# A change to a kernel

A Trainium2 kernel in raw Bass. Each change is traced through the code before it is run; then its result is given, and at the end why.

## The inputs

From the reference program:

~~~python
D_MODEL = 1024
BATCH = 1
SEQ = 128
DEPTH = 2
DEC_BATCH = 1
DEC_SEQ = 256
PAST_LEN = 128
GRID_W = 64
N_A_LAYERS = (DEPTH + 1) // 2
N_C_LAYERS = DEPTH // 2
MIX_W = D_MODEL
A_W = MIX_W // 2
HD_A = 64
H_A = A_W // HD_A
W_LORA = 64
A_LORA = 64
G_LORA = 128
A_COLS = 3 * A_W + 2 * W_LORA + 2 * A_LORA + G_LORA
B_W = MIX_W - A_W
H_B = 4
GD_B = B_W // H_B
CHUNK = 128
AB_COLS = A_COLS + 2 * B_W
CONV_W = 31
CONV_HALF = CONV_W // 2
N_KEYS = 128
N_EXPERTS = N_KEYS * N_KEYS
PEER_HEADS = 8
PEER_TOPK = 16
D_QUERY = 256
D_HALF = D_QUERY // 2
PEER_BLOCK = 128
EPS = 1e-6
LN_EPS = 1e-5
GN_EPS = 64e-5
kernel_name = 'hybrid_rwkv7_gmlp_conformer_peer_dit_step'
~~~

The reference program's inputs, by name, type and shape:

~~~text
x_prompt: float32 [1, 128, 1024]
x_sample: float32 [1, 256, 1024]
state_rwkv: float32 [1, 1, 2, 8, 64, 64]
c: float32 [1, 1024]
c_ctx: float32 [1024]
w_mod: float32 [2, 1024, 6144]
b_mod: float32 [2, 6144]
norm1: float32 [2, 1024]
norm2: float32 [2, 1024]
norm_f: float32 [1024]
w_in_ab: float32 [1, 1024, 2944]
mu_a: float32 [1, 1920]
w0: float32 [1, 2, 512]
w2: float32 [1, 2, 64, 512]
a0: float32 [1, 2, 512]
a2: float32 [1, 2, 64, 512]
g2: float32 [1, 128, 512]
k_k: float32 [1, 512]
k_a: float32 [1, 512]
r_k: float32 [1, 512]
lnx_g: float32 [1, 512]
lnx_b: float32 [1, 512]
lnv_g: float32 [1, 512]
lnv_b: float32 [1, 512]
w_s: float32 [1, 4, 128, 128]
b_s: float32 [1, 4, 128]
w_out_ab: float32 [1, 1024, 1024]
w_pw1: float32 [1, 1024, 2048]
b_pw1: float32 [1, 2048]
conv_k: float32 [1, 31, 1024]
conv_b: float32 [1, 1024]
lnc_g: float32 [1, 1024]
lnc_b: float32 [1, 1024]
w_pw2: float32 [1, 1024, 1024]
b_pw2: float32 [1, 1024]
w_query: float32 [2, 1024, 2048]
sub_keys: float32 [2, 2, 128, 128]
expert_u: float32 [2, 16384, 1024]
expert_v: float32 [2, 16384, 1024]
~~~

## The kernel

This version passes the check below. Parts that the changes do not touch are left out, as marked.

~~~python
from contextlib import ExitStack
import numpy as np
import concourse.bass as bass
from concourse import mybir
P = 128
D = 1024
DC = D // P
T_CTX, T_LAT = 128, 256
T = T_CTX + T_LAT
GROUPS = ((0, T_CTX), (T_CTX, T))
A_W = 512
HEAD = 64
NP_ = A_W // P
A_CH = 15
IN_CH = 23
CHUNK = 64
NCH = T // CHUNK
TS = T + 1
LAT0 = T_CTX + 1
CONV_W, HALO = 31, 15
ROW = 64
NROW = T // ROW
ROWP = ROW + 2 * HALO
DVE_TAPS = 24
PE_TAPS = CONV_W - DVE_TAPS
TAP_ROUND = 4
NK = 128
RING = 4
SPLIT = 4
IN_SPLIT = 3
QT = 4
JQ = NK // QT
TL = T_LAT
GRP = TL // JQ
SEQ_TILES = 16 + NK * 2
SLOTS = 128
GRING = 5
ALU = mybir.AluOpType
ACT = mybir.ActivationFunctionType
AX = mybir.AxisListType.X
# ... lines 41 to 44 left out
GATE_UP = 2.0 ** 14
U32 = mybir.dt.uint32
EPS, LN_EPS, GN_EPS = 1e-6, 1e-5, 64e-5
TQ = T // 4
DECAY = float(np.exp(-0.5))
LOWEST = -3.4e38
SMALL = [
# ... lines 52 to 55 left out
MIXER = [
# ... lines 57 to 62 left out
def offsets(entries):
    at, out = 0, {}
    for name, n in entries:
        out[name] = (at, n)
        at += n
    return out, at
SM, NSMALL = offsets(SMALL)
MX, NMIXER = offsets(MIXER)
HEAD_T = 2 * DC
STREAM = [("in", IN_CH)] + [("mod%d" % _k, DC) for _k in range(2, 10)] + [
    ("out", 8), ("peer0", SEQ_TILES), ("pw1", 16), ("mod10", DC), ("mod11", DC), ("pw2", 8), ("peer1", SEQ_TILES)]
POS, _at = {}, 0
for _part, _n in STREAM:
    POS[_part] = _at
    _at += _n
N_DENSE0 = POS["peer0"]
N_DENSE = POS["peer1"] - SEQ_TILES
T_Q0, T_PW1, T_Q1 = HEAD_T + N_DENSE0, HEAD_T + N_DENSE0 + 16, HEAD_T + N_DENSE + 16
EARLY = 2
def dense(n):
    return n + 1 - (SEQ_TILES if n >= POS["pw1"] else 0)
U_START = JQ + JQ // 2
START = [("q", j) for j in range(16)] + [("u", j) for j in range(U_START)]
N_START = len(START)
ROUTED = N_START - 3
class Phase:
    def __init__(self, first, bodies, what, kind, gates, uq, u0, vq, gq, rows):
        self.first, self.bodies, self.what, self.kind, self.gates = first, bodies, what, kind, gates
        self.uq, self.u0, self.vq, self.gq, self.rows = uq, u0, vq, gq, rows
        self.n_u, self.n_v, self.n_g = what.count("u"), what.count("v"), sum(gates)
PHASES = (
    Phase(64, 4, "uuuu", "NNNN", (2, 2, 2, 2), 1, 16, None, 0, (1, 2, 1, 2)),
    Phase(80, 16, "vuvu", "DDND", (0, 1, 0, 1), 2, 0, 0, 1, (1, 1, 2, 1)),
    Phase(144, 16, "vuvu", "DDND", (0, 1, 0, 1), 3, 0, 1, 2, (1, 1, 2, 1)),
    Phase(208, 8, "vvvv", "DDND", (1, 1, 1, 1), None, 0, 2, 3, (1, 1, 1, 1)),
    Phase(240, 8, "vvvv", "DDND", (0, 0, 0, 0), None, 0, 3, None, (1, 1, 2, 1)),
)
KIND = "P" * N_START + "".join(p.kind * p.bodies for p in PHASES)
N_U = NK
N_ROWS = 2 * SLOTS
FIRST_DOTS = 104
assert len(KIND) == SEQ_TILES and sum(sum(p.rows) * p.bodies for p in PHASES) == N_ROWS
RESTS = {k: KIND.count(k) for k in "PDN"}
ROUNDS = RESTS["P"] + RESTS["D"]
def upto(kinds, e):
    return sum(KIND[:e + 1].count(k) for k in kinds)
def place_free(e):
    return e + 1 if e >= 0 and KIND[e] == "N" else e - 2.5
LOAD_ORDER = sorted(range(SEQ_TILES), key=lambda e: place_free(e - RING))
def split_v(p):
    return [k for k in range(4) if p.what[k] == "v" and p.kind[k] != "N"]
def whole_v(p):
    return [k for k in range(4) if p.what[k] == "v" and p.kind[k] == "N"]
SPLIT_V, WHOLE_V = [], []
N_SPLIT_V = N_WHOLE_V = 0
for _p in PHASES:
    SPLIT_V.append(N_SPLIT_V)
    WHOLE_V.append(N_WHOLE_V)
    N_SPLIT_V += _p.bodies * len(split_v(_p))
    N_WHOLE_V += _p.bodies * len(whole_v(_p))
def val(i, a, b):
    return i * a + b
class Steps:
    def __init__(self, eng, sem):
        self.eng, self.sem, self.n = eng, sem, 0
    def mark(self, ins):
        self.n += 1
        ins.then_inc(self.sem, 1)
    def settle(self):
        self.eng.wait_ge(self.sem, self.n)
    def link(self, ins):
        self.mark(ins)
        self.settle()
def tcol(c):
    return c * CHUNK + (1 if c * CHUNK >= T_CTX else 0)
SEG = ((0, 0, T_CTX), (T_CTX, LAT0, T_LAT))
SCAN = (
    ((("lat", 2), ("ctx", 0)), (("lat", 3), ("ctx", 1)), (("lat", 4),), (("lat", 5),)),
    ((("lat", 5), ("ctx", 1)), (("lat", 4), ("ctx", 0)), (("lat", 3),), (("lat", 2),)),
)
MOD_COL = 448
PARTS = ((0, 0), (0, 1), (1, 0))
LEVELS = (2, 4, 8, 16, 32)
def pair_jobs(d):
    jobs = [("LT", "V"), ("LAK", "V"), ("MRB", "V"), ("MRK", "V")]
    if d == 0:
        jobs.append(("VTOK", "A"))
    jobs.append(("D0", "V"))
    for n in LEVELS:
        jobs.append(("F%d" % n, "A"))
        jobs.append(("GT%d" % n, "V"))
        if n != LEVELS[-1]:
            jobs.append(("TR%d" % n, "A"))
    jobs += [("BTOK", "A"), ("KTOK", "A")]
    return [(name, g, e) for name, e in jobs for g in range(3)]
def scan_jobs(d):
    out = []
    for s in range(4):
        out += [("X", s, "A"), ("U", s, "A"), ("S", s, "V"), ("Y", s, "V")]
    return out
RW_JOBS = []
for _d in range(2):
    RW_JOBS += [(_d,) + j for j in pair_jobs(_d)] + [(_d,) + j for j in scan_jobs(_d)]
RW_AT = {j[:3]: i for i, j in enumerate(RW_JOBS)}
RW_BANKS = 7
MOD_STEP, MOD_EVAC, MOD_TURN, MOD_ADD = {}, {}, {}, {}
# ... lines 169 to 174 left out
RW_EV = []
_c = {"A": 0, "V": 0}
for _j in RW_JOBS:
    _c[_j[3]] += 1
    RW_EV.append((_j[3], _c[_j[3]]))
def build_trunk(nc, x_t, small_d, mixer_d, w_tiles, e_u, e_v, u_rows, v_rows, y_t, s_new):
    ctx = ExitStack()
    with ctx:
        def sb(name, cols, dt=F32):
            return ctx.enter_context(nc.sbuf_tensor(name, [P, cols], dt))
        def sem(name):
            return ctx.enter_context(nc.semaphore(name))
        x_sb = sb("x_sb", DC * T)
        x3 = x_sb[:, :].rearrange("p (c t) -> p c t", t=T)
        ring = sb("ring", RING * D)
        small = sb("small", NSMALL)
        modv = sb("modv", 192)
# ... lines 192 to 194 left out
        IN_AT = 20032
        MROW = D
        ARENA = 44096 - NMIXER - DC * T - 4
        with ExitStack() as mixers:
            h_sb = mixers.enter_context(nc.sbuf_tensor("h_sb", [P, DC * T + 4], F32))
            smallm = mixers.enter_context(nc.sbuf_tensor("smallm", [P, NMIXER], F32))
            arena = mixers.enter_context(nc.sbuf_tensor("arena", [P, ARENA], F32))
        with ExitStack() as parts:
            parts.enter_context(nc.sbuf_tensor("before_parts", [P, DC * T + 4 + NMIXER + IN_AT], F32))
            in_split = parts.enter_context(nc.sbuf_tensor("in_split", [P, IN_SPLIT * 2 * D], F32R))
            in_h = parts.enter_context(nc.sbuf_tensor("in_h", [P, 2 * DC * T], F32R))
        assert IN_AT + IN_SPLIT * 2 * D + 2 * DC * T <= ARENA - MROW
        in_hp = in_h[:, :].rearrange("p (x c t) -> p x c t", x=2, t=T)
        h3 = h_sb[:, 0:DC * T].rearrange("p (c t) -> p c t", t=T)
        split = sb("split", SPLIT * 2 * D, F32R)
        with ExitStack() as parts:
            h_plain = parts.enter_context(nc.sbuf_tensor("h_plain", [P, 2 * DC * T], F32))
        h_parts = sb("h_parts", 2 * DC * T, F32R)
        hp4 = h_parts[:, :].rearrange("p (x c t) -> p x c t", x=2, t=T)
        h_lat = h_plain[:, :].rearrange("p (x c t) -> p x c t", x=2, t=T)[:, :, :, 0:T_CTX]
        coef_parts = sb("coef_parts", 3 * 2 * TL, F32R)
        cp4 = coef_parts[:, :].rearrange("p (s x t) -> p s x t", s=3, t=TL)
        coef_whole = sb("coef_whole", 2 * TL)
        routes_t = sb("routes_t", 4 * TL, F16)
        gate_t = sb("gate_t", 4 * TL, F16)
        hot_i = sb("hot_i", 2 * GRP * P, F16)
        hot_j = sb("hot_j", GRP * JQ, F16)
        hot_g = sb("hot_g", 2 * GRP * 2 * JQ, F16)
        QW = JQ * TL
# ... lines 224 to 230 left out
        halves = [ctx.enter_context(nc.psum_tensor("banks%d" % i, [P, 4 * 512], F32)) for i in range(2)]
        bank = [halves[i // 4][:, i % 4 * 512:i % 4 * 512 + 512] for i in range(8)]
        spread_ln, spread = (a[:, :].rearrange("p (g t) -> p g t", g=4)[:, :, 0:TQ] for a in halves)
        def quarters(a):
            return a.rearrange("p (g t) -> p g t", g=4)
        def sm(name, a=0, b=None):
            buf, at = (small, SM) if name in SM else (smallm, MX)
            o, n = at[name]
            return buf[:, o + a:o + (n if b is None else b)]
        def ar(o, n):
            assert o + n <= ARENA, (o, n)
            return arena[:, o:o + n]
# ... lines 243 to 247 left out
        s_small = sem("small_landed")
        w_land = [sem("w_landed%d" % i) for i in range(RING)]
        dense_used = sem("dense_tile_used")
        tile_used = sem("split_tile_used")
# ... lines 252 to 345 left out
        gelu_done = sem("gelu_done")
# ... lines 347 to 354 left out
        ZP = o
        zp = ar(o, A_CH * (TS + 2)).rearrange("p (c t) -> p c t", t=TS + 2)
        GM = ZP + A_CH * (TS + 2)
# ... lines 358 to 366 left out
        def take(n):
            nonlocal o
            r = ar(o, n)
            o += n
            return r
        def c4(a):
            return a.rearrange("p (c t) -> p c t", t=TS)
# ... lines 374 to 388 left out
        gq = bt_
# ... lines 390 to 392 left out
        CO = DC * NROW * ROWP
# ... lines 394 to 401 left out
        buf4 = gated[:, :].rearrange("p (w j t) -> p w j t", w=2, t=TL)
        def pairs(ap):
            return ap.rearrange("p t (c u) -> p t c u", u=2)
# ... lines 405 to 411 left out
        def row_slot(g):
            return rows[:, g % GRING * D:(g % GRING + 1) * D]
# ... lines 414 to 420 left out
        def take(n):
            nonlocal o
            r = picks[:, o:o + n]
            o += n
            assert o <= 4632 + 9 * P
            return r
# ... lines 427 to 451 left out
        def head_tile(i):
            if i < 4:
                return smallm[:, i * D:(i + 1) * D]
            if i < 7:
                return h_sb[:, (i - 4) * D:(i - 3) * D]
            if i == 7:
                return ar(3072 + 2 * T, D)
            return ar(ZP + A_CH * (TS + 2) + (i - 8) * D, D)
        assert ZP + A_CH * (TS + 2) + DC * D <= IN_AT
        def mod_bank(k):
            return bank[2 + k if k < 2 else 7 if k < 10 else (5, 2)[k - 10]]
        def pw2_bank(m):
            return bank[(4, 5, 6, 0, 1, 2, 3, 4)[m]]
        def half_bank(p):
            return bank[4 + p if p < 3 else 0]
        def spread_bank(g):
            return bank[4 + g if g < 3 else 3]
        def norm_bufs(which):
            return ((sq3, h3, root, rstd), (psq, ph, proot, prstd), (fsq, ph, proot, prstd))[which]
        def row(a, m):
            return a[:, m, :].rearrange("p (r t) -> p r t", t=ROW)
# ... lines 473 to 475 left out
            def put(n, src, free, count):
                if free is not None:
                    sp.wait_ge(free, count)
                sl = n % RING
                sp.dma_start(ring[:, sl * D:(sl + 1) * D], src).then_inc(w_land[sl], 16)
            def tile_free(l, e):
                if KIND[e] == "P":
                    return lo_pool, RESTS["P"] * l + upto("P", e)
                if KIND[e] == "D":
                    return lo_dve, RESTS["D"] * l + upto("D", e)
                return tile_used, SEQ_TILES * l + e + 1 + SPLIT
            def load(n, src):
                m = n - RING
                if m < 0:
                    put(n, src, None, 0)
                elif m < N_DENSE0:
                    put(n, src, dense_used, dense(m))
                elif m < POS["pw1"]:
                    put(n, src, *tile_free(0, m - N_DENSE0))
                elif m < POS["peer1"]:
                    put(n, src, dense_used, dense(m))
                else:
                    put(n, src, *tile_free(1, m - POS["peer1"]))
# ... lines 499 to 538 left out
        def _(pool):
# ... lines 540 to 546 left out
            def rests(l):
                n0, e0 = POS["peer%d" % l], SEQ_TILES * l
                def rest(e):
                    r, p_ = (n0 + e) % RING, (e0 + e) % SPLIT
                    pool.wait_ge(hi_ready, ROUNDS * l + upto("PD", e))
                    pool.tensor_tensor(split[:, (2 * p_ + 1) * D:(2 * p_ + 2) * D], ring[:, r * D:(r + 1) * D],
                                       split[:, 2 * p_ * D:(2 * p_ + 1) * D].bitcast(F32), ALU.subtract)\
                        .then_inc(lo_pool, 1)
                def fetch(g):
                    n = N_ROWS * l + g
                    if n >= GRING:
                        pool.wait_ge(row_used, n - GRING + 1)
                    s, table = g % SLOTS, u_rows if g < SLOTS else v_rows
                    pool.indirect_dma_start(row_slot(n), None, table,
                                            bass.IndirectOffsetOnAxis(ap=row_at[:, s:s + 1], axis=0))\
                        .then_inc(row_land[n % GRING], 16)
# ... lines 563 to 594 left out
        def _(act):
            st = Steps(act, a_step)
            norm_n = [0]
            def mod_evac(k):
                if k < 2:
                    act.wait_ge(head_rows, k + 1)
                else:
                    act.wait_ge(dense_used, dense(POS["mod%d" % k] + 7))
                    act.wait_ge(row_mm, k - 1)
                act.activation(mrow[:, (k % 2) * 512:(k % 2 + 1) * 512], mod_bank(k)[:, :], ACT.Copy)\
                   .then_inc(row_ready, 1)
            def round_tile(l, e, it=None):
                n = POS["peer%d" % l] + e
                r, p_ = n % RING, (SEQ_TILES * l + e) % SPLIT
                i = 0 if it is None else it
                act.wait_ge(w_land[r], val(i, 16, 16 * (n // RING + 1)))
                act.wait_ge(tile_used, val(i, 4, SEQ_TILES * l + e + 1))
                act.activation(split[:, 2 * p_ * D:(2 * p_ + 1) * D], ring[:, r * D:(r + 1) * D], ACT.Copy)\
                   .then_inc(hi_ready, 1)
            def in_round(m):
                n = POS["in"] + m
                act.wait_ge(w_land[n % RING], 16 * (n // RING + 1))
                o = m % IN_SPLIT * 2 * D
                act.activation(in_split[:, o:o + D], ring[:, n % RING * D:(n % RING + 1) * D], ACT.Copy)\
                   .then_inc(in_hi, 1)
            def norm_act(l, which, ready=None, count=None):
# ... lines 621 to 633 left out
                if which < 2:
# ... lines 635 to 637 left out
                    act.wait_ge(mod_ready, 2 * l + which + 1)
                    if which == 1 and l == 0:
                        act.wait_ge(s_out, 32)
                    if which == 1:
                        for e in range(EARLY):
                            round_tile(l, e)
                    for c in range(DC):
# ... lines 645 to 652 left out
                        if which == 1:
                            act.wait_ge(h_ready, DC * (2 * l + 1) + c + 1)
                            act.activation(hp4[:, 0, c], ph[:, c], ACT.Copy).then_inc(hi_h, 1)
            act.sem_inc(gelu_done, 2)
            act.wait_ge(s_small, 16)
            act.activation(silc, silc, ACT.Silu).then_inc(silc_ready, 1)
# ... lines 659 to 690 left out
            for d in range(2):
# ... lines 692 to 710 left out
                for j, (dd, name, g, e) in enumerate(RW_JOBS):
                    if j in MOD_EVAC and dd == d:
                        mod_evac(MOD_EVAC[j])
                    if dd != d or e != "A":
# ... lines 715 to 738 left out
            act.wait_ge(st_in, 5)
            act.activation(gq, gy, ACT.Square).then_inc(act_ready, 1)
            for p in range(4):
                act.wait_ge(st_mm, 12 + p + 1)
                act.activation(gmean[:, p, :], bank[4 + p][:, 0:TS], ACT.Sqrt, bias=epsb[:, 2:3]).then_inc(st_rt, 1)
            norm_act(0, 1, res_done, lambda c: c + 1)
            def peer_act(l):
                E0, U0, M0 = SEQ_TILES * l, N_U * l, NK * l
                for e in range(EARLY, SPLIT):
                    round_tile(l, e)
                for e, (kind, j) in enumerate(START):
                    act.wait_ge(tile_used, E0 + e + 1 + SPLIT)
                    if kind == "q":
                        if j >= 2:
                            act.wait_ge(s_mm, 16 * l + j - 1)
                        act.activation(q_sb[:, j % 2, :], bank[j % 2][:, 0:T], ACT.Copy).then_inc(q_evac, 1)
                    else:
                        act.activation(buf4[:, j // JQ, j % JQ, :], bank[(6, 5)[j % 2]][:, 0:TL], ACT.Gelu)\
                           .then_inc(gelu_done, 1)
                    if KIND[e + SPLIT] != "N":
                        round_tile(l, e + SPLIT)
                    if e == 16:
                        for b in range(2):
# ... lines 762 to 768 left out
                    if 1 <= e <= 16:
                        scores(l, e - 1)
                    if e == N_START - 8:
                        act.wait_ge(cand_max, l + 1)
                        act.activation(ge, ge, ACT.Exp).then_inc(e_ready, 1)
                    if e == ROUTED:
                        for k in range(3):
                            act.wait_ge(route_t, 3 * l + k + 1)
                            act.activation(routeT[:, k] if k < 2 else gateT[:, 0],
                                           bank[2 + k][:, 0:TL].unsqueeze(2).to_broadcast([P, TL, 2]), ACT.Copy)\
                               .then_inc(route_e, 1)
                def dots_gelu(n, a, b):
                    act.wait_ge(row_used, N_ROWS * l + b)
                    act.activation(dots[:, a:b], dots[:, a:b], ACT.Gelu).then_inc(dots_act, 1)
                for at, stage in enumerate(PHASES):
                    own, whole = split_v(stage), whole_v(stage)
                    after = PHASES[at + 1].kind if at + 1 < len(PHASES) else None
                    def coef_hi(i, k):
                        j = val(i, stage.n_v, stage.what[:k].count("v"))
                        act.activation(cp4[:, own.index(k), 0, :],
                                       buf4[:, stage.vq % 2, bass.ds(j, 1), :].rearrange("p o t -> p (o t)"),
                                       ACT.Copy).then_inc(chi, 1)
                    def coef_copy(i, k):
                        j = val(i, stage.n_v, stage.what[:k].count("v"))
                        sl = whole.index(k)
                        act.activation(coef_whole[:, sl * TL:(sl + 1) * TL],
                                       buf4[:, stage.vq % 2, bass.ds(j, 1), :].rearrange("p o t -> p (o t)"),
                                       ACT.Copy).then_inc(cwhole, 1)
                    def body(i, last):
                        n = 0
                        for k in range(4):
                            e = stage.first + k
                            act.wait_ge(tile_used, val(i, 4, E0 + e + 1 + SPLIT))
                            if k in own and not last:
                                coef_hi(i + 1, k)
                            if k in whole and not last:
                                coef_copy(i + 1, k)
                            target = after if last else stage.kind
                            if target is not None and target[k] != "N":
                                round_tile(l, e + SPLIT, it=i)
                            if stage.what[k] == "u":
                                act.activation(buf4[:, stage.uq % 2, bass.ds(val(i, stage.n_u, stage.u0 + n), 1), :]
                                               .rearrange("p o t -> p (o t)"), bank[(6, 5)[n % 2]][:, 0:TL], ACT.Gelu)\
                                   .then_inc(gelu_done, 1)
                                n += 1
                    if stage.vq is not None:
                        act.wait_ge(mult_done, M0 + (stage.vq + 1) * JQ + 2)
                        for k in own:
                            coef_hi(0, k)
                        for k in whole:
                            coef_copy(0, k)
                    if stage.vq == 1:
                        dots_gelu(0, 0, FIRST_DOTS)
                    if stage.vq == 2:
                        dots_gelu(1, FIRST_DOTS, SLOTS)
                    with act.Fori(0, stage.bodies - 1) as it:
                        body(it, False)
                    body(stage.bodies - 1, True)
                for b in range(2):
                    for hf in range(2):
                        act.activation(otok[:, b, hf * 512:(hf + 1) * 512], bank[2 * b + hf][:, :], ACT.Copy)\
                           .then_inc(out_evac, 1)
            def scores(l, j):
                act.wait_ge(s_mm, 16 * l + j + 1)
                if 16 * l + j >= 2:
                    act.wait_ge(s_free, 16 * l + j - 1)
                act.activation(sc_sb[:, j % 2, :, :], bank[2 + j % 2][:, 0:T].rearrange("p (b k) -> p b k", k=P),
                               ACT.Copy).then_inc(s_evac, 1)
            peer_act(0)
            norm_act(1, 0, out_used, lambda c: 2 * c + 2)
            for m in range(8):
                act.wait_ge(dense_used, dense(POS["pw1"] + 2 * m + 1))
                act.activation(glug[:, m % 2, :], bank[2 * (m % 2) + 1][:, 0:T], ACT.Sigmoid,
                               bias=sm("b_pw1", 8 + m, 9 + m)).then_inc(glu_g, 1)
                act.wait_ge(glu_done, m + 1)
                act.activation(zc[:, m, 0, HALO + ROW:ROWP], zc[:, m, 1, HALO:2 * HALO], ACT.Copy)\
                   .then_inc(halo_done, 1)
                act.activation(zc[:, m, 1, 0:HALO], zc[:, m, 0, ROW:HALO + ROW], ACT.Copy).then_inc(halo_done, 1)
# ... lines 847 to 873 left out
        def _(pe):
            norm_n = [0]
            def landed(n):
                pe.wait_ge(w_land[n % RING], 16 * (n // RING + 1))
            def wt(n, c):
                o = (n % RING) * D + c * P
                return ring[:, o:o + P]
            def norm_pe(which=0):
                sq3 = norm_bufs(which)[0]
                u = norm_n[0]
                norm_n[0] += 1
                for c in range(DC):
                    pe.wait_ge(sq_ready, DC * u + c + 1)
                    for g in range(4):
                        mm = pe.matmul(bank[0][32 * g:32 * g + 32, 0:TQ], sm("mean_d", 0, 32),
                                       sq3[:, c, TQ * g:TQ * g + TQ], start=(c == 0), stop=(c == DC - 1),
                                       skip_group_check=True)
                mm.then_inc(ss_ready, 1)
            def norm_spread(which=0):
                rstd = norm_bufs(which)[3]
                u = norm_n[0]
                pe.wait_ge(rs_ready, u)
                for g in range(4):
                    mm = pe.matmul(bank[4 + g][:, 0:TQ], sm("mean_d")[32 * g:32 * g + 32],
                                   rstd[32 * g:32 * g + 32, 0:TQ], start=True, stop=True)
                mm.then_inc(rs_spread, 1)
            def linear(n, out, rhs, ready=None, before=0):
                landed(n)
                for c in range(DC):
                    if ready is not None:
                        pe.wait_ge(ready, before + c + 1)
                    mm = pe.matmul(out, wt(n, c), rhs[c], start=(c == 0), stop=(c == DC - 1))
                mm.then_inc(dense_used, 1)
            hs = [h3[:, c, :] for c in range(DC)]
            pe.sem_inc(tok_mm, 2)
            pe.sem_inc(tile_used, SPLIT)
            pe.wait_ge(silc_ready, 1)
            def mod_step(k, q):
# ... lines 912 to 920 left out
                for c in (2 * q, 2 * q + 1):
                    n = POS["mod%d" % k] + c
                    for hf in range(2):
                        o = (n % RING) * D + hf * 512
                        g = 32 * (hf + 2 * (c % 2))
                        mm = pe.matmul(mod_bank(k)[g:g + 2, :], sil3[:, c, :], ring[:, o:o + 512],
                                       start=False, stop=True, skip_group_check=True)
                    mm.then_inc(dense_used, 1)
            def mod_rows(k):
                for q in range(4):
                    mod_step(k, q)
            def head_mod_rows(k):
                pe.matmul(mod_bank(k)[:, :], nil[:, 0:P], nil.unsqueeze(1).to_broadcast([P, 2, 2 * P]),
                          start=True, stop=True)
                for c in range(DC):
                    if c % 2 == 0:
                        pe.wait_ge(head_land[(DC * k + c) // 2], 32)
                    for hf in range(2):
                        g = 32 * (hf + 2 * (c % 2))
                        mm = pe.matmul(mod_bank(k)[g:g + 2, :], sil3[:, c, :],
                                       head_tile(DC * k + c)[:, hf * 512:(hf + 1) * 512],
                                       start=False, stop=True, skip_group_check=True)
                mm.then_inc(head_rows, 1)
            def mod_turn(k):
                pe.wait_ge(row_ready, k + 1)
                if k >= 1:
                    pe.wait_ge(mod_added, k)
                for c in range(8):
                    o = MOD_COL + 2 * c
                    r, hf = (k % 2) * 512 + c % 4 * P, c // 4
                    mm = pe.matmul(bank[7][:, o:o + 2], mrow[:, r:r + P], sm("sel", 2 * hf, 2 * hf + 2),
                                   start=True, stop=True)
                mm.then_inc(row_mm, 1)
# ... lines 954 to 959 left out
            for m in range(IN_CH):
# ... lines 961 to 963 left out
                for c in range(DC):
                    if m == 0:
                        pe.wait_ge(in_h_lo, c + 1)
                    for x, y in PARTS:
                        o = (m % IN_SPLIT * 2 + x) * D + c * P
                        mm = pe.matmul(bank[m % 4][:, 0:T], in_split[:, o:o + P], in_hp[:, y, c, :],
                                       start=(c == 0 and x == 0 and y == 0), stop=(c == DC - 1 and x == 1))
                mm.then_inc(dense_used, 1)
            pe.wait_ge(z_evac, IN_CH)
# ... lines 973 to 1017 left out
            def H(hp):
                return slice(hp * 64, hp * 64 + 64)
# ... lines 1020 to 1060 left out
                    def unit(a, w, hp):
                        return a[H(hp), g * 512 + w * 64:g * 512 + w * 64 + 64]
                    def tok(a, w, hp):
                        c0 = tcol(2 * g + w // 4)
                        return a[H(hp), w % 4, c0:c0 + 64]
# ... lines 1066 to 1079 left out
                                    def un(a):
                                        return a[hh, g3 * 512 + w * 64:g3 * 512 + w * 64 + 64]
# ... lines 1082 to 1178 left out
            def peer_pe(l):
                E0, U0, M0, N0 = SEQ_TILES * l, N_U * l, NK * l, POS["peer%d" % l]
                def part(e, x, a, b):
                    o = (2 * ((E0 + e) % SPLIT) + x) * D
                    return split[:, o + a:o + b]
                def rest_ready(e, kind, i=0):
                    done, n = (lo_pool, RESTS["P"]) if KIND[e] == "P" else (lo_dve, RESTS["D"])
                    pe.wait_ge(done, val(i, kind.count(KIND[e]), n * l + upto(KIND[e], e)))
                def product(e, out, chunks, t0=0):
                    for c in chunks:
                        for x, y in PARTS:
                            mm = pe.matmul(out, part(e, x, c * P, (c + 1) * P), hp4[:, y, c, t0:],
                                           start=(c == 0 and x == 0 and y == 0), stop=(c == DC - 1 and x == 1))
                    return mm
                def whole_product(e, out):
                    r = (N0 + e) % RING * D
                    for c in range(DC):
                        mm = pe.matmul(out, ring[:, r + c * P:r + (c + 1) * P], h_lat[:, :, c, :],
                                       start=(c == 0), stop=(c == DC - 1))
                    return mm
                def score(j):
                    c = j % 2
                    pe.wait_ge(q_evac, 16 * l + j + 1)
                    if 16 * l + j >= 2:
                        pe.wait_ge(s_evac, 16 * l + j - 1)
                    for b in range(3):
                        mm = pe.matmul(bank[2 + j % 2][:, b * P:(b + 1) * P], q_sb[:, j % 2, b * P:(b + 1) * P],
                                       sm("sk", (2 * l + c) * P, (2 * l + c + 1) * P), start=True, stop=True)
                    mm.then_inc(s_mm, 1)
                for e, (kind, j) in enumerate(START):
# ... lines 1209 to 1224 left out
                    else:
                        pe.wait_ge(gelu_done, U0 + j + 1)
                        product(e, bank[(6, 5)[j % 2]][:, 0:TL], range(DC), T_CTX).then_inc(tile_used, 1)
                    if 1 <= e <= 16:
                        score(e - 1)
# ... lines 1230 to 1235 left out
                for at, stage in enumerate(PHASES):
                    own, whole = split_v(stage), whole_v(stage)
                    def tokens(i, s):
                        g = M0 + stage.gq * JQ + s
                        pe.wait_ge(mult_done, val(i, stage.n_g, g + 1))
                        pe.wait_ge(oh_ready, val(i, 2 * stage.n_g, 2 * (g + 1)))
                        for x in range(GRP):
                            for y in range(2):
                                mm = pe.matmul(bank[(7, 4)[s % 2]][:, x * JQ:(x + 1) * JQ], oh_i[:, s % 2, x, :],
                                               oh_g[:, s % 2, x, y, :], start=(y == 0), stop=(y == 1))
                        mm.then_inc(tok_mm, 1)
                    def values(e, sl):
                        for b in range(2):
                            for hf in range(2):
                                for x, y in PARTS:
                                    mm = pe.matmul(bank[2 * b + hf][:, :], cp4[:, sl, x, b * P:(b + 1) * P],
                                                   part(e, y, hf * 512, (hf + 1) * 512), start=False, stop=True,
                                                   skip_group_check=True)
                        mm.then_inc(tile_used, 1)
                    def whole_values(e, sl):
                        r = (N0 + e) % RING * D
                        for b in range(2):
                            for hf in range(2):
                                mm = pe.matmul(bank[2 * b + hf][:, :], coef_whole[:, sl * TL + b * P:sl * TL + (b + 1) * P],
                                               ring[:, r + hf * 512:r + (hf + 1) * 512],
                                               start=False, stop=True, skip_group_check=True)
                        mm.then_inc(tile_used, 1)
                    def body(i):
                        n = s = 0
                        for k in range(4):
# ... lines 1266 to 1269 left out
                            if stage.what[k] == "u":
                                pe.wait_ge(gelu_done, val(i, stage.n_u, U0 + stage.uq * JQ + stage.u0 + n + 1))
                                out = bank[(6, 5)[n % 2]][:, 0:TL]
                                if stage.kind[k] == "N":
                                    pe.wait_ge(w_land[(N0 + e) % RING], val(i, 16, 16 * ((N0 + e) // RING + 1)))
                                    whole_product(e, out).then_inc(tile_used, 1)
                                else:
# ... lines 1277 to 1279 left out
                            elif k in own:
                                rest_ready(e, stage.kind, i)
                                pe.wait_ge(clo, val(i, len(own), N_SPLIT_V * l + SPLIT_V[at] + own.index(k) + 1))
                                values(e, own.index(k))
                            else:
                                pe.wait_ge(w_land[(N0 + e) % RING], val(i, 16, 16 * ((N0 + e) // RING + 1)))
                                pe.wait_ge(cwhole, val(i, len(whole), N_WHOLE_V * l + WHOLE_V[at] + whole.index(k) + 1))
                                whole_values(e, whole.index(k))
                    if at == 0:
# ... lines 1289 to 1310 left out
            def mean(c):
                pe.wait_ge(conv_done, c + 1)
                return pe.matmul(bank[4][:, 0:T], sm("mean_d"), acc[:, c, :], start=(c == 0), stop=(c == DC - 1))
            def taps(m):
                pe.wait_ge(halo_done, 2 * m + 2)
                pe.wait_ge(diag_ready, PE_TAPS * (m + 1))
                if m >= 2:
                    pe.wait_ge(conv_done, m - 1)
                for w in range(PE_TAPS):
                    t = DVE_TAPS + w
                    mm = pe.matmul(bank[6 + m % 2][:, 0:T].rearrange("p (r t) -> p r t", t=ROW), diag[:, m, w, :],
                                   zc[:, m, :, t:t + ROW], start=(w == 0), stop=(w == PE_TAPS - 1))
                mm.then_inc(tap_mm, 1)
# ... lines 1324 to 1372 left out
        def _(dve):
# ... lines 1374 to 1378 left out
            def bc(ap, shape):
                return ap.to_broadcast(shape)
            def norm_inverse(which):
                root, rstd = norm_bufs(which)[2:]
                norm_n[0] += 1
                dve.wait_ge(rt_ready, norm_n[0])
                dve.reciprocal(rstd[:, 0:TQ], root[:, 0:TQ]).then_inc(rs_ready, 1)
# ... lines 1386 to 1502 left out
                def band(lev):
                    o = (d * 6 + lev) * 64
                    return sm("bands", o, o + 64).unsqueeze(1).to_broadcast([P, 8, 64])
# ... lines 1506 to 1513 left out
                    def grp(a):
                        return a[:, g * 512:(g + 1) * 512].rearrange("p (w t) -> p w t", t=64)
# ... lines 1516 to 1583 left out
            for p in range(4):
# ... lines 1585 to 1596 left out
                ins.then_inc(mix_ready, 1)
            def residual(l, gate, c, src, done):
                for g, (a, b) in enumerate(GROUPS):
                    ins = dve.scalar_tensor_tensor(x3[:, c, a:b], src[:, a:b], mod4[:, l, gate + c, g:g + 1],
                                                   x3[:, c, a:b], ALU.mult, ALU.add)
                    if done is not None:
                        ins.then_inc(done, 1)
                return ins
# ... lines 1605 to 1609 left out
            def top16(rows, vals, idxs, tmps, free=None):
                for r, v in zip(rows, vals):
                    st.mark(dve.max(v[:, 0:8], r))
                st.settle()
                for r, v, i, t in zip(rows, vals, idxs, tmps):
# ... lines 1615 to 1617 left out
                for n, (v, t) in enumerate(zip(vals, tmps)):
                    ins = dve.max(v[:, 8:16], t)
                    if n == 0 and free is not None:
                        ins.then_inc(free, 1)
                        dve.wait_ge(free, free_n[0])
# ... lines 1623 to 1628 left out
            def peer_dve(l):
# ... lines 1630 to 1684 left out
                dve.wait_ge(route_e, 3 * l + 3)
                st.link(dve.tensor_tensor(gate_rest, bank[4][:, 0:TL], gateT[:, 0, :, 0], ALU.subtract))
                st.link(dve.tensor_copy(gateT[:, 1], gate_rest.unsqueeze(2).to_broadcast([P, TL, 2])))
                E0, M0, U0, R0 = SEQ_TILES * l, NK * l, N_U * l, N_ROWS * l
                S0 = N_SPLIT_V * l
                def hots(g):
# ... lines 1691 to 1705 left out
                    op.then_inc(oh_ready, 1)
                def gate(g):
                    q, t = g // JQ, slice(g % JQ * GRP, (g % JQ + 1) * GRP)
                    if g % JQ == 0:
                        dve.wait_ge(gelu_done, U0 + (q + 1) * JQ + 2)
                    dve.wait_ge(tok_mm, M0 + g + 3)
                    dst = buf4[:, q % 2, :, t]
                    dve.scalar_tensor_tensor(dst, bank[(7, 4)[g % 2]][:, 0:JQ * GRP].rearrange("p (t j) -> p j t", j=JQ),
                                             1.0 / GATE_UP, dst, ALU.mult, ALU.mult).then_inc(mult_done, 1)
                def rest(e):
                    r, p_ = (POS["peer%d" % l] + e) % RING, (E0 + e) % SPLIT
                    dve.wait_ge(hi_ready, ROUNDS * l + upto("PD", e))
                    dve.tensor_tensor(split[:, (2 * p_ + 1) * D:(2 * p_ + 2) * D], ring[:, r * D:(r + 1) * D],
                                      split[:, 2 * p_ * D:(2 * p_ + 1) * D].bitcast(F32), ALU.subtract)\
                       .then_inc(lo_dve, 1)
                def coef_lo(at, i, k):
                    stage = PHASES[at]
                    own = split_v(stage)
                    sl, j = own.index(k), i * stage.n_v + stage.what[:k].count("v")
                    dve.wait_ge(chi, S0 + SPLIT_V[at] + i * len(own) + sl + 1)
                    dve.tensor_tensor(cp4[:, sl, 1, :], buf4[:, stage.vq % 2, j, :], cp4[:, sl, 0, :].bitcast(F32),
                                      ALU.subtract).then_inc(clo, 1)
                def take_row(g):
                    n, s = R0 + g, g % SLOTS
                    row_ = row_slot(n)
                    dve.wait_ge(row_land[n % GRING], 16 * (n // GRING + 1))
                    if g < SLOTS:
                        dve.tensor_tensor_reduce(row_, row_, h_ctx[:, :], 1.0, 0.0, ALU.mult, ALU.add,
                                                 dots[:, s:s + 1]).then_inc(row_used, 1)
                    elif s < 2:
                        dve.tensor_scalar(row_sum[:, s], row_, row_gate[:, s:s + 1], None, ALU.mult)\
                           .then_inc(row_used, 1)
                    else:
                        dve.wait_ge(row_used, n - 1)
                        dve.scalar_tensor_tensor(row_sum[:, s % 2], row_, row_gate[:, s:s + 1], row_sum[:, s % 2],
                                                 ALU.mult, ALU.add).then_inc(row_used, 1)
                def row_coefs(n, a, b):
                    dve.wait_ge(dots_act, 2 * l + n + 1)
                    dve.scalar_tensor_tensor(row_gate[:, a:b], dots[:, a:b], 1.0 / GATE_UP, routes[:, 2, 0, a:b],
                                             ALU.mult, ALU.mult).then_inc(coef_done, 1)
                    dve.wait_ge(coef_done, 2 * l + n + 1)
                dve.wait_ge(ctx_h, 2 * l + 2)
                g = row = 0
                hots(0)
                for at, stage in enumerate(PHASES):
                    for k in split_v(stage):
                        coef_lo(at, 0, k)
                    if stage.vq == 1:
                        row_coefs(0, 0, FIRST_DOTS)
                    if stage.vq == 2:
                        row_coefs(1, FIRST_DOTS, SLOTS)
                    for i in range(stage.bodies):
                        for k in range(4):
                            e = stage.first + 4 * i + k
                            for _ in range(stage.gates[k]):
                                if g + 1 < NK:
                                    hots(g + 1)
                                if g % JQ != 0:
                                    gate(g - 1)
                                g += 1
                            if e + SPLIT < SEQ_TILES and KIND[e + SPLIT] == "D":
                                rest(e + SPLIT)
                            if k in split_v(stage) and i + 1 < stage.bodies:
                                coef_lo(at, i + 1, k)
                            if i == stage.bodies - 1 and k == 3 and stage.gq is not None:
                                gate(g - 1)
                            for _ in range(stage.rows[k]):
                                take_row(row)
                                row += 1
                dve.wait_ge(row_used, R0 + N_ROWS)
                dve.tensor_tensor(row_sum[:, 0], row_sum[:, 0], row_sum[:, 1], ALU.add).then_inc(ctx_sum, 1)
                for c in range(DC):
                    dve.wait_ge(out_t, 8 * l + c + 1)
                    residual(l, 40, c, bank[6 + c % 2], out_used)
            peer_dve(0)
            dve.wait_ge(out_used, 16)
            norm_dve(1, 0)
            dve.wait_ge(pool_init, 8)
            def conv(m, i, t):
                out = row((acc, accs)[t % 2], m)
                dve.wait_ge(conv_tap, val(i, TAP_ROUND, m * DVE_TAPS + t - 1))
                dve.scalar_tensor_tensor(out, zc[:, m, :, bass.ds(val(i, TAP_ROUND, t), ROW)],
                                         small[:, bass.ds(val(i, DC * TAP_ROUND, SM["conv_k"][0] + DC * t + m), 1)],
                                         out, ALU.mult, ALU.add).then_inc(conv_tap, 1)
            def conv_join(m):
                dve.wait_ge(tap_mm, m + 1)
                dve.wait_ge(conv_tap, DVE_TAPS * (m + 1))
                st.link(dve.tensor_tensor(acc[:, m, :], acc[:, m, :], accs[:, m, :], ALU.add))
                dve.tensor_tensor(acc[:, m, :], acc[:, m, :], bank[6 + m % 2][:, 0:T], ALU.add)\
                   .then_inc(conv_done, 1)
            for m in range(DC):
                dve.wait_ge(glu_g, m + 1)
                dve.scalar_tensor_tensor(
                    zc[:, m, :, HALO:HALO + ROW], bank[2 * (m % 2)][:, 0:T].rearrange("p (r t) -> p r t", t=ROW),
                    sm("b_pw1", m, m + 1), glug[:, m % 2, :].rearrange("p (r t) -> p r t", t=ROW),
                    ALU.add, ALU.mult).then_inc(glu_done, 1)
                if m >= 2:
                    conv_join(m - 2)
                dve.wait_ge(halo_done, 2 * m + 2)
                dve.tensor_scalar(row(acc, m), zc[:, m, :, 0:ROW], sm("conv_k", m, m + 1), sm("conv_b", m, m + 1),
                                  ALU.mult, ALU.add).then_inc(conv_tap, 1)
                dve.tensor_scalar(row(accs, m), zc[:, m, :, 1:1 + ROW], sm("conv_k", DC + m, DC + m + 1), None,
                                  ALU.mult).then_inc(conv_tap, 1)
# ... lines 1809 to 1834 left out
def _constants():
# ... lines 1836 to 1842 left out
    c["iota"] = np.tile(np.arange(P), (P, 1))
# ... lines 1844 to 1848 left out
    for d in range(2):
        lo, hi = (s, t) if d == 0 else (t, s)
        for n in (1, 2, 4, 8, 16, 32):
            bands.append((lo // (2 * n) == hi // (2 * n)) & (lo // n % 2 == 0) & (hi // n % 2 == 1))
    c["bands"] = np.concatenate(bands, 1)
    c["eye64"] = (s == t)
# ... lines 1855 to 1859 left out
    c["keep"] = np.tile(keep.reshape(1, -1), (P, 1))
# ... lines 1861 to 1865 left out
def _cols(v):
    return v.reshape(-1, P).T
def _tiles(w):
    n = w.shape[1] // P
    return w.reshape(DC, P, n, P).transpose(2, 1, 0, 3).reshape(n, P, D)
def kernel(**inputs):
# ... lines 1872 to 1911 left out
    ap = {k: nc.dram_tensor("in_" + k, v.shape, F32, kind="ExternalInput").ap() for k, v in arrays.items()}
    y_t = nc.dram_tensor("y_t", (D, T), F32, kind="ExternalOutput").ap()
    s_new = nc.dram_tensor("s_new", (2, NP_, P, HEAD), F32, kind="ExternalOutput").ap()
# ... lines 1915 to 1922 left out
~~~

## The check

Each version is built for the chip and then run in the instruction-level simulator with its race detector on. The run must end, and the outputs must be finite and agree with the reference within bounds. A version can fail by a data race, a semaphore race, a deadlock, NaN or inf, wrong values, a read of memory that it has not written, or a refusal by the build. The simulator fills memory that was never written with NaN and refuses most reads of bytes that still belong to an earlier tile.

## Change 1, to the kernel above

~~~diff
--- before.py
+++ after.py
@@ -108,6 +108,11 @@
     return sum(KIND[:e + 1].count(k) for k in kinds)
 def place_free(e):
     return e + 1 if e >= 0 and KIND[e] == "N" else e - 2.5
+RESTS_AT, _at = {e: [] for e in range(N_START, SEQ_TILES)}, 0
+for _e in range(N_START + SPLIT, SEQ_TILES):
+    if KIND[_e] == "D":
+        _at = max(_at, _e - 2 if KIND[_e - RING] == "N" else _e - SPLIT)
+        RESTS_AT[_at].append(_e)
 LOAD_ORDER = sorted(range(SEQ_TILES), key=lambda e: place_free(e - RING))
 def split_v(p):
     return [k for k in range(4) if p.what[k] == "v" and p.kind[k] != "N"]
@@ -799,6 +804,11 @@
                         for k in range(4):
                             e = stage.first + k
                             act.wait_ge(tile_used, val(i, 4, E0 + e + 1 + SPLIT))
+                            if stage.what[k] == "u":
+                                act.activation(buf4[:, stage.uq % 2, bass.ds(val(i, stage.n_u, stage.u0 + n), 1), :]
+                                               .rearrange("p o t -> p (o t)"), bank[(6, 5)[n % 2]][:, 0:TL], ACT.Gelu)\
+                                   .then_inc(gelu_done, 1)
+                                n += 1
                             if k in own and not last:
                                 coef_hi(i + 1, k)
                             if k in whole and not last:
@@ -806,11 +816,6 @@
                             target = after if last else stage.kind
                             if target is not None and target[k] != "N":
                                 round_tile(l, e + SPLIT, it=i)
-                            if stage.what[k] == "u":
-                                act.activation(buf4[:, stage.uq % 2, bass.ds(val(i, stage.n_u, stage.u0 + n), 1), :]
-                                               .rearrange("p o t -> p (o t)"), bank[(6, 5)[n % 2]][:, 0:TL], ACT.Gelu)\
-                                   .then_inc(gelu_done, 1)
-                                n += 1
                     if stage.vq is not None:
                         act.wait_ge(mult_done, M0 + (stage.vq + 1) * JQ + 2)
                         for k in own:
@@ -1763,15 +1768,15 @@
                                 if g % JQ != 0:
                                     gate(g - 1)
                                 g += 1
-                            if e + SPLIT < SEQ_TILES and KIND[e + SPLIT] == "D":
-                                rest(e + SPLIT)
-                            if k in split_v(stage) and i + 1 < stage.bodies:
-                                coef_lo(at, i + 1, k)
-                            if i == stage.bodies - 1 and k == 3 and stage.gq is not None:
-                                gate(g - 1)
                             for _ in range(stage.rows[k]):
                                 take_row(row)
                                 row += 1
+                            if i == stage.bodies - 1 and k == 3 and stage.gq is not None:
+                                gate(g - 1)
+                            if k in split_v(stage) and i + 1 < stage.bodies:
+                                coef_lo(at, i + 1, k)
+                            for x in RESTS_AT[e]:
+                                rest(x)
                 dve.wait_ge(row_used, R0 + N_ROWS)
                 dve.tensor_tensor(row_sum[:, 0], row_sum[:, 0], row_sum[:, 1], ALU.add).then_inc(ctx_sum, 1)
                 for c in range(DC):
~~~

### Trace

1. The diff in order.
 - Module level: new dict `RESTS_AT`, which maps a DVE slot to the D tiles whose `rest` runs there. It also reuses `_at`.
 - ACT `body`: the Gelu of a "u" slot (reads bank 6/5, writes `buf4`, increments `gelu_done`) moves ahead of `coef_hi`, `coef_copy` and `round_tile`.
 - DVE slot tail: was rest, `coef_lo`, closing `gate`, rows; becomes rows, closing `gate`, `coef_lo`, rests from `RESTS_AT[e]`. Touches `split`, `cp4`, `buf4`, `row_sum`, `lo_dve`, `clo`, `mult_done`, `row_used`.

2. `RESTS_AT` by hand. N_START=64; tiles 64..79 are N, then "DDND" repeats to 271.
 - Tile 80: `KIND[76]` is N, slot 78. Tile 81: slot 79. Tile 83: `KIND[79]` is N, slot 81.
 - Tile 84: `KIND[80]` is D, max(81, 80)=81. Tile 85: 81. Tile 87: 83; 88: 84; 89: 85; then always e-4, up to 271 at 267.
 - Every D tile appears once in ascending order, so `lo_dve` counts by `upto("D", e)` still name the right tile. All keys lie in 64..267. `POS` is complete before `_at` is reused.

3. Does the later rest(80) close a cycle through the loads? `LOAD_ORDER` keys give 80 (77), 84 (77.5), 81 (78), 85 (78.5), 82 (79), 83 (80), 87, 88, 89, 86 (83). Load 84 waits `lo_dve` for 80, and load 81 sits behind it on the SP queue.
 - ACT slot 77 reaches `round_tile(81)` and blocks until rest(80), now at the end of DVE slot 78.
 - DVE slot 78 has two gates; the second needs that slot's first tokens from PE. Even if tokens follow the product (the lines are partly left out), tile 78 needs the Gelu of tile 76, because `gelu_done` starts at 2. ACT issued that Gelu in slot 76.
 - Tile 79 needs Gelu 77, now issued before the blocking `round_tile(81)`. PE is thus not held at 79 by that Gelu. DVE reaches rest(80), whose `hi_ready` came from ACT slot 76. No cycle.

4. Next trips.
 - DVE slot 79: gates, rows, gate(31), rest(81). `hi_ready` for 81 follows load 81, now released. Load 85 then passes, and 82 and 83 wait `tile_used` of 78 and 79, both reachable.
 - ACT slot 79: Gelu, `round_tile(83)`, then the `mult_done` wait for gate(31), which precedes rest(81) on DVE. Then `coef_hi(0, 0)`; DVE's `coef_lo(1, 0, 0)` meets its `chi`.
 - DVE slot 80: `coef_lo(1, 1, 0)` needs ACT's `coef_hi` after tile 80 is used. Tile 80 has rest(80) and `clo`; satisfied.
 - DVE slot 81: rests 83, 84, 85 need ACT slots 79, 80, 81; the last needs only tile 81 used, whose rest was at 79. PE needs rest(83) at tile 83, later.

5. Steady state: slot 84 runs `coef_lo` then rest(88), while ACT runs `coef_hi` then `round_tile(88)`. DVE follows ACT's production order. Load 88 needs `lo_dve` of 84, done at slot 81. Load 90 stands behind 93, which needs rest(89) at slot 85, before PE needs tile 90. Phase 3 uses k=0,1,3 in the same pairing.

6. Can the earlier Gelu overwrite coefficients? Phase 1 has `uq % 2 == vq % 2 == 0`. At k=1 it writes index 2i, read by `coef_hi(i, 0)` and `coef_lo(i, 0)`. PE used `clo` for tile 80+4i, and ACT already waited for tile 81+4i. At k=3 it writes 2i+1, already copied by `coef_copy(i, 2)`. "u" slots are never v slots, so the Gelu really moves only past `round_tile`, which touches other buffers. Its `tile_used` wait still precedes the PSUM read.

7. Rows earlier, closing gate later. Rows through phase 1 total 24+80=104=FIRST_DOTS, satisfying `dots_gelu` at phase 2 before any later DVE wait. `fetch` waits only on `row_used`. The closing gate and a next-body `coef_lo` never share a slot. gate(95) at slot 207 still precedes phase 3's ACT wait.

8. Is a rest safe against the tile in its `split` slot? `hi_ready` follows ACT's `tile_used` wait, so PE has finished with the slot. The ring source cannot be reloaded before `lo_dve`. Operands and shapes are unchanged. `hots` is partly left out, but its order against the gates is untouched.

9. The riskiest change is rest(80) at slot 78, which gates load 81. It is closed by PE needing only Gelu 76 to reach tile 78. No fault is found; a pass is forecast.

Verdict before the run: it passes the check (chance of passing: 90 in 100).

### Result

The version passed the check. It also gave the right result on a Trainium2 chip.

## Why change 1 passed

A near version deadlocked:

~~~text
DeadlockException: Deadlock detected!
simulate(): machine quiescent with 41 timeline(s) still parked — deadlock:
  core 0 I-12727: parked on SemWait { wait: SyncWait { sync_type: semaphore, id: 128, ant_name: Some("coef_rest_ready"), wait_mode: sem_ge_reg, wait_value: None, wait_reg: Some("PE_tmp_12724") }, receive_overhead_ns: 29 }
  core 0 I-1768: parked on SemWait { wait: SyncWait { sync_type: semaphore, id: 142, ant_name: Some("rows_used"), wait_mode: sem_ge_imm, wait_value: Some(25), wait_reg: None }, receive_overhead_ns: 8 }
[cut]
~~~

From that version to this one:

~~~diff
--- before.py
+++ after.py
@@ -109,8 +109,9 @@
 def place_free(e):
     return e + 1 if e >= 0 and KIND[e] == "N" else e - 2.5
-RESTS_AT = {e: [] for e in range(N_START, SEQ_TILES)}
+RESTS_AT, _at = {e: [] for e in range(N_START, SEQ_TILES)}, 0
 for _e in range(N_START + SPLIT, SEQ_TILES):
     if KIND[_e] == "D":
-        RESTS_AT[_e - 1 if KIND[_e - RING] == "N" else _e - SPLIT].append(_e)
+        _at = max(_at, _e - 2 if KIND[_e - RING] == "N" else _e - SPLIT)
+        RESTS_AT[_at].append(_e)
 LOAD_ORDER = sorted(range(SEQ_TILES), key=lambda e: place_free(e - RING))
 def split_v(p):
~~~

The tight place is the end of phase 0. ACT's last `round_tile` there is for tile 83, and the first `coef_hi(0, 0)` of the next phase stands behind it. `LOAD_ORDER` puts load 85 (key 78.5) before load 83 (key 80), and load 85 waits `lo_dve` for tile 81. DVE runs `coef_lo(1, 0, 0)` before slot 80, and that waits for ACT's `chi`. So rest(81) must run by slot 79, on the near side of that `coef_lo`. The line `_at = max(_at, _e - 2 if KIND[_e - RING] == "N" else _e - SPLIT)` puts it at slot 79. The rule comes from the code: in-order waits on each queue must not close a ring.

The near version's `_e - 1` put rest(81) at slot 80. Then load 83 waits behind load 85, load 85 for rest(81), DVE for `chi`, and ACT for load 83. The message fits: PE is parked on "coef_rest_ready", likely the `clo` wait for tile 80, and "rows_used" waits for 25, likely in `fetch`. Phase 0 takes 4 × 6 = 24 rows, so DVE never reached row 25, in slot 80.

The `max` also keeps the rests ascending. The near version listed 84 at slot 80 before 83 at slot 82, so `lo_dve` would have counted the wrong tile; not run.

The trace in hindsight. Step 4 decided it: it places rest(81) at slot 79, releases load 85, and only then lets ACT finish `round_tile(83)` and issue `coef_hi(0, 0)`. Step 2 is false in "All keys lie in 64..267": the dict's keys run 64..271, and the slots that hold a rest run from 78 to 267. Step 9 is false in "The riskiest change is rest(80) at slot 78": the ring that deadlocked runs through rest(81), and the near version, with rest(80) at slot 79, likely finished it, since PE stood at `clo`. Step 3 assumed a token order in left-out lines; the pass shows that no deadlock followed there. Step 8 set aside the partly left-out `hots`. The result also settles the `buf4` doubt of step 6 for this run.

To carry over. When subtractions that free ring slots are moved later on an in-order queue, trace the phase boundary: with the load order and the other queues unchanged, each must run before that queue's first wait for an increment which the other engine issues only behind its own wait for a load queued behind the freed slot. Check also that the moved items stay in the order their semaphore counts assume.
